# Eight-row steps with packed fp32 transposes interleaved into the products, a 184-row ring with uneven blocks, constant loads issued early

A Trainium2 kernel in Tile, reviewed for correctness before it was run.

## The reference

~~~python
import numpy as np
def setup_inputs():
    batch, seq_len, in_dim, out_dim = 16, 2048, 256, 256
    rank = 16
    return {
        "x": np.random.randn(batch, seq_len, in_dim).astype(np.float32),
        "W": np.random.randn(in_dim, out_dim).astype(np.float32) * 0.02,
        "lora_A": np.random.randn(in_dim, rank).astype(np.float32) * 0.02,
        "lora_B": np.random.randn(rank, out_dim).astype(np.float32) * 0.02,
        "lora_E": np.random.randn(rank).astype(np.float32),
        "scale": np.float32(1.0),
    }
def reference(x: np.ndarray, W: np.ndarray, lora_A: np.ndarray, lora_B: np.ndarray,
              lora_E: np.ndarray, scale: float) -> np.ndarray:
    batch, seq_len, in_dim = x.shape
    out_dim = W.shape[1]
    x_flat = x.reshape(-1, in_dim)
    y = x_flat @ W
    lora_out = x_flat @ lora_A
    lora_out = lora_out * lora_E
    lora_out = lora_out @ lora_B
    y = y + scale * lora_out
    return y.reshape(batch, seq_len, out_dim).astype(np.float32)
import numpy as _np_drawn
_drawn = setup_inputs
def setup_inputs():
    _np_drawn.random.seed(8457646)
    return _drawn()
~~~

## The kernel before

This version passed the check below.

~~~python
from contextlib import ExitStack
import concourse.bass as bass
import concourse.tile as tile
from concourse import bass_utils, mybir
from concourse._compat import with_exitstack
BLOCK = 32
ORDER = [
    "L8", "W", "L24", "L32", "L32", "L32", "L32", "L32",
    "S8", "S24", "S32", "S32",
    "L16", "L16", "L16", "L16",
    "S32", "S32", "S32", "S32", "S32",
]
RING = 192
G = 4
@with_exitstack
def kernel_body(
    ctx: ExitStack,
    tc: tile.TileContext,
    x: bass.AP,
    W: bass.AP,
    lora_A: bass.AP,
    lora_B: bass.AP,
    lora_E: bass.AP,
    scale: bass.AP,
    out: bass.AP,
):
    nc = tc.nc
    P = 128
    FP32 = mybir.dt.float32
    BF16 = mybir.dt.bfloat16
    x_flat = x.flatten_outer_dims()
    out_flat = out.flatten_outer_dims()
    N, K = x_flat.shape
    M = out_flat.shape[1]
    R = lora_B.shape[0]
    KC = K // P
    ROWS = N // P
    assert K == M and ROWS % BLOCK == 0 and RING % BLOCK == 0
    const = ctx.enter_context(tc.tile_pool(name="const", bufs=1))
    psum = ctx.enter_context(tc.tile_pool(name="psum", bufs=1, space=bass.MemoryType.PSUM))
    ring = nc.alloc_sbuf_tensor("ring", [P, RING, K], FP32).ap()
    a_sb = const.tile([P, KC, R], FP32, name="a_sb")
    e_sb = const.tile([R, 1], FP32, name="e_sb")
    b_sb = const.tile([R, M], FP32, name="b_sb")
    w_sb = const.tile([P, KC, M], FP32, name="w_sb")
    ident_f = const.tile([P, P], FP32, name="ident_f")
    ident = const.tile([P, P], BF16, name="ident")
    b_bf = const.tile([R, M], BF16, name="b_bf")
    ate = const.tile([R, KC, P], BF16, name="ate")
    weff = const.tile([P, KC, M], BF16, name="weff")
    xbs = [const.tile([P, G, K], BF16, name=f"xb_{i}") for i in range(2)]
    xts = [const.tile([P, G, KC, P], BF16, name=f"xt_{i}") for i in range(2)]
    pts = [psum.tile([P, G, KC, P], BF16, name=f"pt_{i}") for i in range(2)]
    pys = [psum.tile([P, G, M], FP32, name=f"py_{i}") for i in range(2)]
    ps_at = psum.tile([R, KC, P], FP32, name="ps_at")
    ps_aeb = psum.tile([P, KC, M], FP32, name="ps_aeb")
    queue, at = [], {"L": 0, "S": 0}
    for what in ORDER:
        if what == "W":
            queue.append(("W", 0, 0))
            continue
        kind, rows = what[0], int(what[1:])
        queue.append((kind, at[kind], rows))
        at[kind] += rows
    assert at == {"L": ROWS, "S": ROWS}
    loads = [(f, n) for kind, f, n in queue if kind == "L"]
    stores = [(f, n) for kind, f, n in queue if kind == "S"]
    assert all(v % G == 0 and f % BLOCK + n <= BLOCK for f, n in loads + stores for v in (f, n))
    sem = lambda name: tc.alloc_semaphore(name)
    s_load = {f: sem(f"load_{f}") for f, _ in loads}
    freed_by = {}
    for f, n in loads:
        if f >= RING:
            freed_by.setdefault(f // BLOCK, sem(f"freed_{f}"))
    n_freed = {b: 16 * sum(f // BLOCK == b - RING // BLOCK for f, _ in stores) for b in freed_by}
    s_last = sem("stores")
    n_last = 16 * sum(f // BLOCK + RING // BLOCK not in freed_by for f, _ in stores)
    s_in, s_w = sem("s_in"), sem("s_w")
    s_t, s_m, s_c = sem("s_t"), sem("s_m"), sem("s_c")
    k_x, k_t, k_y = sem("k_x"), sem("k_t"), sem("k_y")
    s_setup = sem("s_setup")
    def rows_of(flat, f, n):
        b, g = f // BLOCK, f % BLOCK
        block = flat[b * BLOCK * P:(b + 1) * BLOCK * P, :].rearrange("(p b) k -> p b k", b=BLOCK)
        return block[:, g:g + n, :]
    def place(f, n):
        return ring[:, f % RING:f % RING + n, :]
    steps = list(range(0, ROWS, G))
    NS = len(steps)
    assert NS % 2 == 0
    store_ends = {f + n for f, n in stores}
    def load(f, n):
        if f // BLOCK in freed_by and f % BLOCK == 0:
            nc.sync.wait_ge(freed_by[f // BLOCK], n_freed[f // BLOCK])
        return nc.sync.dma_start(out=place(f, n), in_=rows_of(x_flat, f, n)).then_inc(s_load[f], 16)
    first = load(*loads[0])
    tc.no_tile_sem_insts.add(first.ins.name)
    tc.add_to_no_dep_group("early", first.ins)
    fence = nc.sync.nop()
    tc.declare_fence(fence.ins, group="early")
    with tc.tile_critical():
        n_stores = 0
        for kind, f, n in queue[1:]:
            if kind == "W":
                nc.sync.dma_start(
                    out=w_sb, in_=W.rearrange("(c p) m -> p c m", p=P)
                ).then_inc(s_w, 16)
            elif kind == "L":
                load(f, n)
            else:
                n_stores += 1
                nc.sync.wait_ge(s_c, n_stores)
                nc.sync.dma_start(out=rows_of(out_flat, f, n), in_=place(f, n)).then_inc(
                    freed_by.get(f // BLOCK + RING // BLOCK, s_last), 16
                )
        nc.scalar.dma_start(out=a_sb, in_=lora_A.rearrange("(c p) r -> p c r", p=P)).then_inc(s_in, 16)
        nc.scalar.dma_start(out=e_sb, in_=lora_E[:, None]).then_inc(s_in, 16)
        nc.scalar.dma_start(out=b_sb, in_=lora_B).then_inc(s_in, 16)
        nc.gpsimd.memset(ident_f, 0.0).then_inc(s_setup, 1)
        nc.gpsimd.wait_ge(s_setup, 1)
        nc.gpsimd.affine_select(
            out=ident_f,
            in_=ident_f,
            compare_op=mybir.AluOpType.not_equal,
            fill=1.0,
            base=0,
            pattern=[[-1, P]],
            channel_multiplier=1,
        ).then_inc(s_setup, 1)
        def rounded(n):
            r = steps[n]
            if r in s_load:
                nc.vector.wait_ge(s_load[r], 16)
            if n >= 2:
                nc.vector.wait_ge(s_t, n - 1)
            nc.vector.tensor_copy(out=xbs[n % 2], in_=place(r, G)).then_inc(k_x, 1)
        def copied(n):
            nc.vector.wait_ge(s_t, n + 1)
            if n >= 2:
                nc.vector.wait_ge(s_m, n - 1)
            nc.vector.tensor_copy(out=xts[n % 2], in_=pts[n % 2]).then_inc(k_t, 1)
        nc.vector.wait_ge(s_setup, 2)
        nc.vector.tensor_copy(out=ident, in_=ident_f).then_inc(s_setup, 1)
        nc.vector.wait_ge(s_in, 48)
        nc.vector.tensor_copy(out=b_bf, in_=b_sb)
        nc.vector.wait_ge(s_setup, 4)
        nc.vector.tensor_scalar(
            out=ate,
            in0=ps_at,
            scalar1=e_sb,
            scalar2=float(scale),
            op0=mybir.AluOpType.mult,
            op1=mybir.AluOpType.mult,
        ).then_inc(s_setup, 1)
        rounded(0)
        rounded(1)
        nc.vector.wait_ge(s_w, 16)
        nc.vector.wait_ge(s_setup, 6)
        nc.vector.tensor_add(out=weff, in0=w_sb, in1=ps_aeb).then_inc(s_setup, 1)
        for n in range(NS):
            copied(n)
            if n + 2 < NS:
                rounded(n + 2)
        nc.scalar.sem_inc(k_y, 2)
        for n, r in enumerate(steps):
            nc.scalar.wait_ge(s_m, n + 1)
            nc.scalar.copy(out=place(r, G), in_=pys[n % 2]).then_inc(k_y, 1)
            if r + G in store_ends:
                nc.scalar.drain().then_inc(s_c, 1)
        def take(token):
            nc.tensor.wait_ge(token, 1).then_inc(token, -1)
        def transposes(b):
            take(k_x)
            for j in range(G):
                for c in range(KC):
                    t = nc.tensor.transpose(
                        pts[b][:, j, c, :], xbs[b][:, j, c * P:(c + 1) * P], ident
                    )
            t.then_inc(s_t, 1)
        def products(b):
            take(k_t)
            take(k_y)
            for j in range(G):
                for c in range(KC):
                    m = nc.tensor.matmul(
                        pys[b][:, j, :],
                        xts[b][:, j, c, :],
                        weff[:, c, :],
                        start=(c == 0),
                        stop=(c == KC - 1),
                    )
            m.then_inc(s_m, 1)
        nc.tensor.wait_ge(s_setup, 3)
        nc.tensor.wait_ge(s_in, 48)
        for c in range(KC):
            t = nc.tensor.transpose(ps_at[:, c, :], a_sb[:, c, :], ident_f)
        t.then_inc(s_setup, 1)
        nc.tensor.wait_ge(s_setup, 5)
        for c in range(KC):
            m = nc.tensor.matmul(ps_aeb[:, c, :], ate[:, c, :], b_bf, start=True, stop=True)
        m.then_inc(s_setup, 1)
        transposes(0)
        nc.tensor.wait_ge(s_setup, 7)
        left = nc.tensor.alloc_register("left")
        nc.tensor.reg_mov(left, NS // 2 - 1)
        with nc.tensor.While(left):
            transposes(1)
            products(0)
            transposes(0)
            products(1)
            nc.tensor.reg_sub(left, left, 1)
        transposes(1)
        products(0)
        products(1)
        total = nc.sync.alloc_register("total")
        nc.sync.reg_mov(total, n_last)
    tc.no_sync_barrier()
    nc.sync.wait_ge(s_last, total).then_inc(s_setup, 1)
_INS = ['x', 'W', 'lora_A', 'lora_B', 'lora_E', 'scale']
_OUTS = [((16, 2048, 256), 'float32')]
_NUMBERS = {'scale': 1.0}
def kernel(**inputs):
    import numpy as _np
    import concourse.bacc as _bacc
    import concourse.tile as _tile
    from concourse import mybir as _mybir
    from concourse.bass_utils import run_bass_kernel_spmd as _run
    nc = _bacc.Bacc("TRN2", target_bir_lowering=False, num_devices=1)
    arrays, args = {}, []
    for name in _INS:
        if name in _NUMBERS:
            args.append(_NUMBERS[name])
            continue
        a = _np.ascontiguousarray(inputs[name])
        if a.dtype.kind in "iu":
            a = a.astype(_np.int64)
        arrays[f"in_{name}_dram"] = a
        args.append(nc.dram_tensor(f"in_{name}_dram", a.shape, _mybir.dt.from_np(a.dtype), kind="ExternalInput").ap())
    for i, (shape, dtype) in enumerate(_OUTS):
        dt = _mybir.dt.from_np(_np.dtype(dtype))
        args.append(nc.dram_tensor(f"out_{i}_dram", shape, dt, kind="ExternalOutput").ap())
    with _tile.TileContext(nc) as tc:
        kernel_body(tc, *args)
    r = _run(nc, [arrays], core_ids=[0])
    got = tuple(r.results[0][f"out_{i}_dram"] for i in range(len(_OUTS)))
    return got[0]
~~~

## The change

The change halves the number of PE transposes by viewing each pair of bf16 values as one fp32 word. W and lora_A are laid out as "(p c)", so the stride-2 halves of the transposed tile meet the matching weight rows. Steps grow to eight rows, and the transposes of step n+2 are interleaved with the products of step n in one uniform PE loop. The ring shrinks to 184 rows to pay for the larger bf16 buffers, the small constant loads move ahead of the critical section, and the setup PSUM tiles become views of the product tiles.

~~~diff
--- before.py
+++ after.py
@@ -2,17 +2,18 @@
 import concourse.bass as bass
 import concourse.tile as tile
 from concourse import bass_utils, mybir
 from concourse._compat import with_exitstack
-BLOCK = 32
+BLOCKS = [32, 32, 32, 32, 32, 24, 24, 24, 24]
+RING = 184
 ORDER = [
-    "L8", "W", "L24", "L32", "L32", "L32", "L32", "L32",
+    "L8", "W", "L8", "L8", "L8", "L32", "L32", "L32", "L32", "L24",
     "S8", "S24", "S32", "S32",
-    "L16", "L16", "L16", "L16",
-    "S32", "S32", "S32", "S32", "S32",
+    "L8", "L16", "L24", "L24",
+    "S32", "S32", "S24", "S24", "S24", "S24",
 ]
-RING = 192
-G = 4
+G = 8
+H = 4
 @with_exitstack
 def kernel_body(
     ctx: ExitStack,
     tc: tile.TileContext,
@@ -34,27 +35,26 @@
     M = out_flat.shape[1]
     R = lora_B.shape[0]
     KC = K // P
     ROWS = N // P
-    assert K == M and ROWS % BLOCK == 0 and RING % BLOCK == 0
+    assert K == M and sum(BLOCKS) == ROWS
     const = ctx.enter_context(tc.tile_pool(name="const", bufs=1))
     psum = ctx.enter_context(tc.tile_pool(name="psum", bufs=1, space=bass.MemoryType.PSUM))
     ring = nc.alloc_sbuf_tensor("ring", [P, RING, K], FP32).ap()
     a_sb = const.tile([P, KC, R], FP32, name="a_sb")
     e_sb = const.tile([R, 1], FP32, name="e_sb")
     b_sb = const.tile([R, M], FP32, name="b_sb")
     w_sb = const.tile([P, KC, M], FP32, name="w_sb")
     ident_f = const.tile([P, P], FP32, name="ident_f")
-    ident = const.tile([P, P], BF16, name="ident")
     b_bf = const.tile([R, M], BF16, name="b_bf")
     ate = const.tile([R, KC, P], BF16, name="ate")
     weff = const.tile([P, KC, M], BF16, name="weff")
     xbs = [const.tile([P, G, K], BF16, name=f"xb_{i}") for i in range(2)]
-    xts = [const.tile([P, G, KC, P], BF16, name=f"xt_{i}") for i in range(2)]
-    pts = [psum.tile([P, G, KC, P], BF16, name=f"pt_{i}") for i in range(2)]
-    pys = [psum.tile([P, G, M], FP32, name=f"py_{i}") for i in range(2)]
-    ps_at = psum.tile([R, KC, P], FP32, name="ps_at")
-    ps_aeb = psum.tile([P, KC, M], FP32, name="ps_aeb")
+    xts = [const.tile([P, G, P, KC], BF16, name=f"xt_{i}") for i in range(2)]
+    pts = [psum.tile([P, G, P], FP32, name=f"pt_{i}") for i in range(2)]
+    pys = [psum.tile([P, H, M], FP32, name=f"py_{i}") for i in range(2)]
+    ps_at = pys[0][:R, 0:KC, :P]
+    ps_aeb = pys[1][:, 0:KC, :]
     queue, at = [], {"L": 0, "S": 0}
     for what in ORDER:
         if what == "W":
             queue.append(("W", 0, 0))
@@ -64,59 +64,60 @@
         at[kind] += rows
     assert at == {"L": ROWS, "S": ROWS}
     loads = [(f, n) for kind, f, n in queue if kind == "L"]
     stores = [(f, n) for kind, f, n in queue if kind == "S"]
-    assert all(v % G == 0 and f % BLOCK + n <= BLOCK for f, n in loads + stores for v in (f, n))
+    block_of = [(sum(BLOCKS[:i]), n) for i, n in enumerate(BLOCKS) for _ in range(n)]
+    assert all(block_of[f] == block_of[f + n - 1] for f, n in loads + stores)
+    assert all(v % G == 0 for piece in loads + stores for v in piece)
     sem = lambda name: tc.alloc_semaphore(name)
     s_load = {f: sem(f"load_{f}") for f, _ in loads}
-    freed_by = {}
-    for f, n in loads:
-        if f >= RING:
-            freed_by.setdefault(f // BLOCK, sem(f"freed_{f}"))
-    n_freed = {b: 16 * sum(f // BLOCK == b - RING // BLOCK for f, _ in stores) for b in freed_by}
-    s_last = sem("stores")
-    n_last = 16 * sum(f // BLOCK + RING // BLOCK not in freed_by for f, _ in stores)
+    s_freed, s_last = sem("freed"), sem("stores")
+    n_freed = sum(16 for f, _ in stores if f < ROWS - RING)
+    n_last = sum(16 for f, _ in stores if f >= ROWS - RING)
     s_in, s_w = sem("s_in"), sem("s_w")
     s_t, s_m, s_c = sem("s_t"), sem("s_m"), sem("s_c")
     k_x, k_t, k_y = sem("k_x"), sem("k_t"), sem("k_y")
     s_setup = sem("s_setup")
     def rows_of(flat, f, n):
-        b, g = f // BLOCK, f % BLOCK
-        block = flat[b * BLOCK * P:(b + 1) * BLOCK * P, :].rearrange("(p b) k -> p b k", b=BLOCK)
-        return block[:, g:g + n, :]
+        first, rows = block_of[f]
+        block = flat[first * P:(first + rows) * P, :].rearrange("(p b) k -> p b k", b=rows)
+        return block[:, f - first:f - first + n, :]
     def place(f, n):
         return ring[:, f % RING:f % RING + n, :]
     steps = list(range(0, ROWS, G))
     NS = len(steps)
-    assert NS % 2 == 0
+    assert NS % 2 == 0 and RING % G == 0
     store_ends = {f + n for f, n in stores}
     def load(f, n):
-        if f // BLOCK in freed_by and f % BLOCK == 0:
-            nc.sync.wait_ge(freed_by[f // BLOCK], n_freed[f // BLOCK])
         return nc.sync.dma_start(out=place(f, n), in_=rows_of(x_flat, f, n)).then_inc(s_load[f], 16)
-    first = load(*loads[0])
-    tc.no_tile_sem_insts.add(first.ins.name)
-    tc.add_to_no_dep_group("early", first.ins)
+    early = [
+        load(*loads[0]),
+        nc.scalar.dma_start(out=a_sb, in_=lora_A.rearrange("(p c) r -> p c r", c=KC)).then_inc(s_in, 16),
+        nc.scalar.dma_start(out=e_sb, in_=lora_E[:, None]).then_inc(s_in, 16),
+        nc.scalar.dma_start(out=b_sb, in_=lora_B).then_inc(s_in, 16),
+    ]
+    for dma in early:
+        tc.no_tile_sem_insts.add(dma.ins.name)
+        tc.add_to_no_dep_group("early", dma.ins)
     fence = nc.sync.nop()
     tc.declare_fence(fence.ins, group="early")
     with tc.tile_critical():
         n_stores = 0
         for kind, f, n in queue[1:]:
             if kind == "W":
                 nc.sync.dma_start(
-                    out=w_sb, in_=W.rearrange("(c p) m -> p c m", p=P)
+                    out=w_sb, in_=W.rearrange("(p c) m -> p c m", c=KC)
                 ).then_inc(s_w, 16)
             elif kind == "L":
+                if f == RING:
+                    nc.sync.wait_ge(s_freed, n_freed)
                 load(f, n)
             else:
                 n_stores += 1
                 nc.sync.wait_ge(s_c, n_stores)
                 nc.sync.dma_start(out=rows_of(out_flat, f, n), in_=place(f, n)).then_inc(
-                    freed_by.get(f // BLOCK + RING // BLOCK, s_last), 16
+                    s_freed if f < ROWS - RING else s_last, 16
                 )
-        nc.scalar.dma_start(out=a_sb, in_=lora_A.rearrange("(c p) r -> p c r", p=P)).then_inc(s_in, 16)
-        nc.scalar.dma_start(out=e_sb, in_=lora_E[:, None]).then_inc(s_in, 16)
-        nc.scalar.dma_start(out=b_sb, in_=lora_B).then_inc(s_in, 16)
         nc.gpsimd.memset(ident_f, 0.0).then_inc(s_setup, 1)
         nc.gpsimd.wait_ge(s_setup, 1)
         nc.gpsimd.affine_select(
             out=ident_f,
@@ -127,24 +128,26 @@
             pattern=[[-1, P]],
             channel_multiplier=1,
         ).then_inc(s_setup, 1)
         def rounded(n):
-            r = steps[n]
-            if r in s_load:
-                nc.vector.wait_ge(s_load[r], 16)
-            if n >= 2:
-                nc.vector.wait_ge(s_t, n - 1)
-            nc.vector.tensor_copy(out=xbs[n % 2], in_=place(r, G)).then_inc(k_x, 1)
+            if n >= NS:
+                nc.vector.sem_inc(k_x, 1)
+                return
+            if steps[n] in s_load:
+                nc.vector.wait_ge(s_load[steps[n]], 16)
+            nc.vector.tensor_copy(out=xbs[n % 2], in_=place(steps[n], G)).then_inc(k_x, 1)
         def copied(n):
-            nc.vector.wait_ge(s_t, n + 1)
-            if n >= 2:
-                nc.vector.wait_ge(s_m, n - 1)
-            nc.vector.tensor_copy(out=xts[n % 2], in_=pts[n % 2]).then_inc(k_t, 1)
-        nc.vector.wait_ge(s_setup, 2)
-        nc.vector.tensor_copy(out=ident, in_=ident_f).then_inc(s_setup, 1)
+            if n < 2:
+                nc.vector.wait_ge(s_t, n + 1)
+            else:
+                nc.vector.wait_ge(s_m, 2 * (n - 1))
+            nc.vector.tensor_copy(
+                out=xts[n % 2].rearrange("p g r c -> p (g r c)"),
+                in_=pts[n % 2].rearrange("p g r -> p (g r)").bitcast(BF16),
+            ).then_inc(k_t, 1)
         nc.vector.wait_ge(s_in, 48)
         nc.vector.tensor_copy(out=b_bf, in_=b_sb)
-        nc.vector.wait_ge(s_setup, 4)
+        nc.vector.wait_ge(s_setup, 3)
         nc.vector.tensor_scalar(
             out=ate,
             in0=ps_at,
             scalar1=e_sb,
@@ -152,67 +155,65 @@
             op0=mybir.AluOpType.mult,
             op1=mybir.AluOpType.mult,
         ).then_inc(s_setup, 1)
         rounded(0)
+        nc.vector.wait_ge(s_w, 16)
+        nc.vector.wait_ge(s_setup, 5)
+        nc.vector.tensor_add(out=weff, in0=w_sb, in1=ps_aeb).then_inc(s_setup, 1)
         rounded(1)
-        nc.vector.wait_ge(s_w, 16)
-        nc.vector.wait_ge(s_setup, 6)
-        nc.vector.tensor_add(out=weff, in0=w_sb, in1=ps_aeb).then_inc(s_setup, 1)
         for n in range(NS):
             copied(n)
-            if n + 2 < NS:
-                rounded(n + 2)
+            rounded(n + 2)
         nc.scalar.sem_inc(k_y, 2)
-        for n, r in enumerate(steps):
-            nc.scalar.wait_ge(s_m, n + 1)
-            nc.scalar.copy(out=place(r, G), in_=pys[n % 2]).then_inc(k_y, 1)
-            if r + G in store_ends:
+        for h in range(ROWS // H):
+            nc.scalar.wait_ge(s_m, h + 1)
+            nc.scalar.copy(out=place(h * H, H), in_=pys[h % 2]).then_inc(k_y, 1)
+            if (h + 1) * H in store_ends:
                 nc.scalar.drain().then_inc(s_c, 1)
         def take(token):
             nc.tensor.wait_ge(token, 1).then_inc(token, -1)
-        def transposes(b):
+        def transpose(b, j):
+            return nc.tensor.transpose(
+                pts[b][:, j, :], xbs[b][:, j, :].bitcast(FP32), ident_f
+            )
+        def step(b):
+            take(k_t)
             take(k_x)
             for j in range(G):
-                for c in range(KC):
-                    t = nc.tensor.transpose(
-                        pts[b][:, j, c, :], xbs[b][:, j, c * P:(c + 1) * P], ident
-                    )
-            t.then_inc(s_t, 1)
-        def products(b):
-            take(k_t)
-            take(k_y)
-            for j in range(G):
+                if j % H == 0:
+                    take(k_y)
+                transpose(b, j)
                 for c in range(KC):
                     m = nc.tensor.matmul(
-                        pys[b][:, j, :],
-                        xts[b][:, j, c, :],
+                        pys[j // H][:, j % H, :],
+                        xts[b][:, j, :, c],
                         weff[:, c, :],
                         start=(c == 0),
                         stop=(c == KC - 1),
                     )
-            m.then_inc(s_m, 1)
-        nc.tensor.wait_ge(s_setup, 3)
+                if j % H == H - 1:
+                    m.then_inc(s_m, 1)
+        nc.tensor.wait_ge(s_setup, 2)
         nc.tensor.wait_ge(s_in, 48)
         for c in range(KC):
             t = nc.tensor.transpose(ps_at[:, c, :], a_sb[:, c, :], ident_f)
         t.then_inc(s_setup, 1)
-        nc.tensor.wait_ge(s_setup, 5)
+        nc.tensor.wait_ge(s_setup, 4)
         for c in range(KC):
             m = nc.tensor.matmul(ps_aeb[:, c, :], ate[:, c, :], b_bf, start=True, stop=True)
         m.then_inc(s_setup, 1)
-        transposes(0)
-        nc.tensor.wait_ge(s_setup, 7)
+        for b in range(2):
+            take(k_x)
+            for j in range(G):
+                t = transpose(b, j)
+            t.then_inc(s_t, 1)
+        nc.tensor.wait_ge(s_setup, 6)
         left = nc.tensor.alloc_register("left")
-        nc.tensor.reg_mov(left, NS // 2 - 1)
+        nc.tensor.reg_mov(left, NS // 2)
         with nc.tensor.While(left):
-            transposes(1)
-            products(0)
-            transposes(0)
-            products(1)
+            step(0)
+            step(1)
             nc.tensor.reg_sub(left, left, 1)
-        transposes(1)
-        products(0)
-        products(1)
         total = nc.sync.alloc_register("total")
         nc.sync.reg_mov(total, n_last)
     tc.no_sync_barrier()
     nc.sync.wait_ge(s_last, total).then_inc(s_setup, 1)
~~~

## The check

The check is the build for the chip, then a run in the instruction-level simulator with its race detector on. The run must end, and the outputs must be finite and agree with the reference within bounds. The ways it can end:

A. it passes
B. a data race: two accesses to the same memory (SBUF, PSUM or DRAM) that nothing orders, a PSUM bank conflict among them
C. a semaphore race: a wait that different increments can meet, or an increment or clear that is not ordered with a wait and can change what the wait sees
D. deadlock or hang: instructions wait on each other for ever, whether the build finds the cycle, the simulator stops, or the run times out
E. NaN or inf turns up in an output or on the way
F. wrong values: finite, but they differ from the reference by more than the check allows
G. a read of memory that was never written or still holds another tile's data, or an access out of bounds
H. the build refuses the kernel: no space, an operand or instruction that the hardware rules do not allow, or a check of the builder such as low-precision accumulation
I. the chip stops the program with an error

## The review, before the run

**Space.** PSUM holds two `pts` of 8·128·4 B = 4 KiB and two `pys` of 4·256·4 B = 4 KiB. That is 16 KiB, all eight banks. In SBUF the ring takes 188416 B and the constants about 22 KB, slightly less than before. Both fit.

**Layout.** A packed word q of a row holds x[2q] and x[2q+1]. After the transpose, `xts[q, j, row, c]` is x[row, 2q+c]. `weff[q, c, :]` is row 2q+c, because W and lora_A both use `"(p c)"`. The sum over c and q is therefore right. Every packed word is a finite, normal fp32 for randn data, so even a multiply by identity preserves the bits. Reading PSUM as bf16 is legal.

**Ring.** The blocks sum to 256, and loads and stores stay inside blocks and do not wrap. Stores starting at 0, 8, 32 and 64 give `n_freed` = 64, which needs all four, and they cover rows 0–95. The reloaded slots are 0–71. `n_last` is 6·16 = 96, again all stores. The ten scalar drains match the ten `s_c` waits.

**Setup chain.** `s_setup` runs 1, 2 (gpsimd), 3 (PE), 4 (DVE), 5 (PE), 6 (DVE), each step behind a wait for the one before. `ps_at` and `ps_aeb` alias `pys`, but the products start only after `wait_ge(s_setup, 6)`, when both have been read.

**PE loop.** There are 16 trips of two steps, so 32 steps.
- `k_t`: 32 increments, 32 takes. Take n proves that `copied(n)` has emptied `pts[b]` and filled `xts[b]`.
- `k_y`: 2 + 64 increments, 64 takes. Take h needs copy h−2, which read the same `pys`.
- `s_m`: 64 increments. `copied(n)` waits for 2(n−1), the end of step n−2. That covers both the last reads of `xts[n % 2]` and the transposes that filled `pts[n % 2]`, since PE completes in order.
- `xbs`: `rounded(n+2)` follows `copied(n)`, whose wait proves that the transposes of step n are done.
- `k_x`: 32 copies plus two `sem_inc` against 2 + 32 takes. The last two transposes work on stale but written data that nobody reads.

**Accumulation.** Each two-matmul group closes before the next `start` in its bank, and the interleaved transposes go to other banks. PE, ACT and DVE always hold different `pts` or `pys` tiles.

**Early DMAs.** Three ACT-queue loads now write pool tiles outside the critical section, with Tile semaphores off. Their readers wait for `s_in` 48, the full sum. The fence sits on sync while these loads are issued from scalar. The existing early load uses the same mechanism, but into a raw tensor, so some build risk remains.

**Least trusted place.** It is `nc.vector.sem_inc(k_x, 1)`. The Trainium skill's PSUM page says that a sequencer-only increment can fire while earlier engine work is still in flight.

The DVE order near the end is `copied(29)`, `rounded(31)`, a wait for `s_m` 58, `copied(30)`, `sem_inc`. The value 58 is the end of step 28, which does not depend on `rounded(31)`. If step 28 ends before `rounded(31)` completes, the dummy token can satisfy step 29's `take(k_x)`. Its transposes would then read `xbs[1]` while it is being written.

By cycle counts, DVE spends about 1.2 + 1.1 µs per step. PE spends at least 16·107 ns plus eight fp32 transposes, about 2.1 µs, and more if fp32 runs slower or the array is cold. If PE is the slower side, take 31 is met by the real token before the dummy exists. If increments of one engine count as ordered, no race is reported at all. No line of code closes this hazard, but it needs an unfavourable timing or a strict ordering model to show.

Chances: A 0.56, B 0.09, C 0.19, D 0.04, E 0.01, F 0.04, G 0.01, H 0.05, I 0.01.

Forecast: A.

## The result

The version failed with a semaphore race.

~~~text
SemaphoreRace: DVE (I-237) increments semaphore 120:k_x from 0 to 1 and is not ordered after PE (I-439)'s wait for it >= 1, which can be met by DVE (I-234) (incremented it to 1) and also by this update: on hardware the wait may pass after either.
~~~

## The repair

A later version passed the same check. Against the failing version:

~~~diff
--- before.py
+++ after.py
@@ -75,7 +75,7 @@
     n_last = sum(16 for f, _ in stores if f >= ROWS - RING)
     s_in, s_w = sem("s_in"), sem("s_w")
     s_t, s_m, s_c = sem("s_t"), sem("s_m"), sem("s_c")
-    k_x, k_t, k_y = sem("k_x"), sem("k_t"), sem("k_y")
+    k_x, k_t, k_y = ([sem(f"{k}_{i}") for i in range(2)] for k in ("k_x", "k_t", "k_y"))
     s_setup = sem("s_setup")
     def rows_of(flat, f, n):
         first, rows = block_of[f]
@@ -130,11 +130,11 @@
         ).then_inc(s_setup, 1)
         def rounded(n):
             if n >= NS:
-                nc.vector.sem_inc(k_x, 1)
+                nc.vector.sem_inc(k_x[n % 2], 1)
                 return
             if steps[n] in s_load:
                 nc.vector.wait_ge(s_load[steps[n]], 16)
-            nc.vector.tensor_copy(out=xbs[n % 2], in_=place(steps[n], G)).then_inc(k_x, 1)
+            nc.vector.tensor_copy(out=xbs[n % 2], in_=place(steps[n], G)).then_inc(k_x[n % 2], 1)
         def copied(n):
             if n < 2:
                 nc.vector.wait_ge(s_t, n + 1)
@@ -143,7 +143,7 @@
             nc.vector.tensor_copy(
                 out=xts[n % 2].rearrange("p g r c -> p (g r c)"),
                 in_=pts[n % 2].rearrange("p g r -> p (g r)").bitcast(BF16),
-            ).then_inc(k_t, 1)
+            ).then_inc(k_t[n % 2], 1)
         nc.vector.wait_ge(s_in, 48)
         nc.vector.tensor_copy(out=b_bf, in_=b_sb)
         nc.vector.wait_ge(s_setup, 3)
@@ -163,10 +163,11 @@
         for n in range(NS):
             copied(n)
             rounded(n + 2)
-        nc.scalar.sem_inc(k_y, 2)
+        for k in k_y:
+            nc.scalar.sem_inc(k, 1)
         for h in range(ROWS // H):
             nc.scalar.wait_ge(s_m, h + 1)
-            nc.scalar.copy(out=place(h * H, H), in_=pys[h % 2]).then_inc(k_y, 1)
+            nc.scalar.copy(out=place(h * H, H), in_=pys[h % 2]).then_inc(k_y[h % 2], 1)
             if (h + 1) * H in store_ends:
                 nc.scalar.drain().then_inc(s_c, 1)
         def take(token):
@@ -176,11 +177,11 @@
                 pts[b][:, j, :], xbs[b][:, j, :].bitcast(FP32), ident_f
             )
         def step(b):
-            take(k_t)
-            take(k_x)
+            take(k_t[b])
+            take(k_x[b])
             for j in range(G):
                 if j % H == 0:
-                    take(k_y)
+                    take(k_y[j // H])
                 transpose(b, j)
                 for c in range(KC):
                     m = nc.tensor.matmul(
@@ -202,7 +203,7 @@
             m = nc.tensor.matmul(ps_aeb[:, c, :], ate[:, c, :], b_bf, start=True, stop=True)
         m.then_inc(s_setup, 1)
         for b in range(2):
-            take(k_x)
+            take(k_x[b])
             for j in range(G):
                 t = transpose(b, j)
             t.then_inc(s_t, 1)
~~~

## Why

**The fault.** The PE consumes `k_x` with `nc.tensor.wait_ge(token, 1).then_inc(token, -1)`. Tokens for both `xbs` buffers go through this one semaphore. The last two tokens are not copies. `rounded(n)` with `n >= NS` does only `nc.vector.sem_inc(k_x, 1)`.

The two pre-loop takes use tokens 0 and 1, and step k then takes token k+2. So step 29, the `step(1)` of the fifteenth trip, takes the token of `rounded(31)`.

DVE order near the end is `copied(29)`, `rounded(31)`, wait `s_m >= 58`, `copied(30)`, then the dummy for 32. The value 58 is 2·29 half-steps, the end of step 28. Step 29's take comes after that point, so nothing orders the dummy behind it. Both the copy of 31 and the dummy of 32 can lift `k_x` to 1 for that wait.

**The message.** It fits these instructions if each printed instruction has one number.
- From `rounded(31)` to the dummy there are three: wait, copy, `sem_inc`. That is I-234 to I-237.
- After `rounded(31)`, DVE still emits 6 instructions. ACT emits 139: one `sem_inc`, 64 waits, 64 copies and 10 drains.
- On the PE, the `take(k_x)` of `step(1)` is number 57, not counting what `While` emits. The sum is 202, and 439 − 234 = 205, which leaves three for `While`.
- With this `take(k_x)`, the neighbouring pair 30/31 would leave none for `While`. Pair 32/33 is excluded too, because `step(1)` takes only odd tokens.

The run itself went the favourable way. I-234 raised `k_x` to 1, the PE took it, and I-237 then moved it "from 0 to 1". The tool objected because that sequence was not guaranteed.

**Why the dummy.** A real `rounded(n+1)` is not ordered after the take of token n either. The earlier version had the same looseness: apart from loads, `rounded(n)` waited only for `s_t` to reach n−1, which says nothing of the take of token n−1. It passed. There, every `k_x` increment came from a `tensor_copy`. This suggests that the checker accepts copies in one engine's order but not a bare `sem_inc` behind a copy. Its exact rule is not shown.

**The repair.** The lines that matter split `k_x` by parity, in both branches of `rounded`, in `step` and in the pre-loop.
- Dummy 32 now increments `k_x[0]`. The previous token there is 30, taken by step 28, and `copied(30)` has already waited for the end of step 28.
- Dummy 33 increments `k_x[1]` after the wait for 60, the end of step 29, which took token 31.
- Step 29's wait on `k_x[1]` can therefore be met only by the copy of 31.
- For earlier n, `copied(n)` waits for step n−2, which took token n. For n = 0 and 1 it waits for `s_t`, raised after that take.

This is a cure: each increment is ordered after the previous take on its own semaphore.

The splits of `k_t` and `k_y` play no part in the reported race. They give those tokens the same strict order. Whether the check would also pass with them shared is not run. By the argument above, splitting `k_x` alone would remove the reported race (not run).

## On a chip

It could do harm on a chip. The Trainium skill's page "VectorE: DVE Perf Modes" counts a semaphore op among the instructions that the sequencer handles alone, and the page "PSUM — Partial Sum Buffer" says that such an increment can fire while earlier engine work is in flight. Step 29 could then transpose `xbs[1]` before `rounded(31)` has finished and spoil the last eight-row step; no chip run is shown.

## The review in hindsight

The review named the cause exactly: `nc.vector.sem_inc(k_x, 1)`, the wait for 58 that covers only step 28, and step 29's `take(k_x)` as the victim. It still gave C 0.19 and chose A.

The step that went wrong was: "If PE is the slower side, take 31 is met by the real token before the dummy exists." That closes an ordering question with an estimate of cycles. The run did go that way, copy first and dummy second, and was refused all the same.

The second weak step was "If increments of one engine count as ordered, no race is reported at all." It was left open as a reason to hope, although the review had just cited the page that says a sequencer-only increment can overtake engine work. The earlier version had no `sem_inc` on `k_x`, so its pass gave no cover for this one.

The bullet "32 copies plus two `sem_inc` against 2 + 32 takes" was correct, but a balanced count does not show which increment meets which wait. Its own sentence "No line of code closes this hazard" taken with the cited page should have moved weight from A to C.

## What to carry to other kernels

For a semaphore that is waited on and then decremented, check for each increment that the consumer's previous take, or the increment that this take is meant to consume, is ordered before it (here copies of one engine are ordered so, a bare `sem_inc` behind a copy is not); balanced totals and a favourable timing do not replace that. Look hardest where a bare `sem_inc` stands in for an engine instruction, for instance in tokens that pad a uniform loop, since it can pass engine work still in flight. With two alternating buffers, one token semaphore per buffer can let the wait that already protects the buffer order the token as well, if that wait proves that the previous take on the same semaphore is done.
